# A change to a kernel

A Trainium2 kernel in raw Bass for eight cores. Each change is traced through the code before it is run; then its result is given, and at the end why.

## The inputs

From the reference program:

~~~python
D_MODEL = 1024
BATCH = 8
SEQ = 2048
DEPTH = 4
DEC_BATCH = 128
DEC_SEQ = 4
PAST_LEN = 16384
PAGE_SIZE = 128
N_MIXERS = 2
N_CONV = (DEPTH + 1) // 2
N_POOL = DEPTH // 2
CONV_W = 3
POOL_WINDOWS = (2, 4, 8, 16)
N_POOL_GROUPS = len(POOL_WINDOWS)
POOL_GROUP = D_MODEL // N_POOL_GROUPS
POOL_HIST = max(POOL_WINDOWS) - 1
D_FF = 2816
N_NORMS = 6
EPS = 1e-6
kernel_name = "macaron_conv_pool_hybrid_step"
def setup_inputs(seed: int = 0) -> dict:
    key = jax.random.key(seed)
    ks = jax.random.split(key, 14)
    f32 = jnp.float32
    nrm = lambda k, shape, sc: jax.random.normal(k, shape, f32) * sc
    return {
        "x_prompt": nrm(ks[0], (BATCH, SEQ, D_MODEL), 1.0),
        "x_sample": nrm(ks[1], (DEC_BATCH, DEC_SEQ, D_MODEL), 1.0),
        "state_conv": nrm(ks[2], (N_CONV, DEC_BATCH, CONV_W - 1, D_MODEL), 1.0),
        "state_pool": nrm(ks[3], (N_POOL, DEC_BATCH, POOL_HIST, D_MODEL), 1.0),
        "norm_gains": 1.0 + nrm(ks[4], (DEPTH, N_NORMS, D_MODEL), 0.1),
        "ffn_w_gate": nrm(ks[5], (DEPTH, 2, D_MODEL, D_FF), D_MODEL ** -0.5),
        "ffn_w_up": nrm(ks[6], (DEPTH, 2, D_MODEL, D_FF), D_MODEL ** -0.5),
        "ffn_w_down": nrm(ks[7], (DEPTH, 2, D_FF, D_MODEL), D_FF ** -0.5),
        "conv_w_in": nrm(ks[8], (N_CONV, D_MODEL, 3 * D_MODEL), D_MODEL ** -0.5),
        "conv_kernel": nrm(ks[9], (N_CONV, CONV_W, D_MODEL), CONV_W ** -0.5),
        "conv_w_out": nrm(ks[10], (N_CONV, D_MODEL, D_MODEL), D_MODEL ** -0.5),
        "pool_w_group": nrm(ks[11], (N_POOL, N_POOL_GROUPS, POOL_GROUP, POOL_GROUP), POOL_GROUP ** -0.5),
        "pool_scale": 1.0 + nrm(ks[12], (N_POOL, D_MODEL), 0.1),
    }
~~~

## The kernel

This version passes the check below. Parts that the changes do not touch are left out, as marked.

~~~python
import heapq
import numpy as np
import concourse.bass as bass
import concourse.mybir as mybir
from concourse.bass_utils import run_bass_kernel_spmd
F32 = mybir.dt.float32
BF16 = mybir.dt.bfloat16
AF = mybir.ActivationFunctionType
ALU = mybir.AluOpType
AX = mybir.AxisListType
D = 1024
NCH = 8
NFC = 22
G0 = 16
NPR = 1024
NSS = 8
NTOK = 1056
TS = 352
NTILE = 3
NPASS = 2
PAD = 16
ACW = PAD + TS
EPS = 1e-6
# ... lines 24 to 32 stand in the diff
def c_act(n, sb=False):
    return 0.172 + 0.000833 * n + (0.022 if sb else 0.0)
# ... lines 35 to 41 stand in the diff
class Sched:
    def __init__(self, nc):
        self.nc = nc
        self.ops = []
        self.lastw = {}
        self.readers = {}
        self.sem = {n: nc.alloc_semaphore("s_" + n) for n in ("pe", "act", "dve", "pool")}
# ... lines 49 to 62 left out
    def op(self, eng, fns, cost, reads=(), writes=(), vts=(), prio=0, margin=0.0, dma=None, nbytes=0,
           tbl=None, final=False, wvt=False):
        o = Op()
        o.idx = len(self.ops)
        o.eng = eng
        o.fns = fns if isinstance(fns, list) else [fns]
        o.cost = cost
        o.prio = (prio, o.idx)
        o.margin = margin
        o.tbl = tbl
        o.final = final
        o.dma = (self.dma_sem(dma), nbytes) if dma else None
        deps = {}
        def dep(d, kind):
            if d is not None and d is not o:
                if deps.get(d.idx, "war") == "war":
                    deps[d.idx] = kind
        for r in reads:
            dep(self.lastw.get(r), "raw")
        for w in writes:
            dep(self.lastw.get(w), "waw")
            for q in self.readers.get(w, ()):
                dep(q, "war")
        for r in reads:
            self.readers.setdefault(r, []).append(o)
        for w in writes:
            self.lastw[w] = o
            self.readers[w] = []
        o.valloc = []
        o.vuse = list(vts)
        for v in vts:
            if not self.vt_ops[v]:
# ... lines 95 to 101 stand in the diff
        o.ndep = len(deps)
        for d in deps:
            self.ops[d].succ.append(o)
        o.ready = 0.0
        o.end = None
        o.bank = None
        self.ops.append(o)
# ... lines 109 to 121 left out
    def deadlines(self):
# ... lines 123 to 128 left out
        for o in reversed(self.glob):
            d = due.get(o.idx, t + 50.0)
            end = d + o.cost
            for q in o.succ:
                end = min(end, late[q.idx] - (0.0 if q.eng == o.eng else LAT[o.eng]) - q.margin)
            for i in self.after.get(o.idx, ()):
                end = min(end, late[i] - LAT[o.eng])
# ... lines 136 to 151 left out
    def run(self):
# ... lines 153 to 157 left out
        self.after = {}
# ... lines 159 to 182 left out
        while done < n:
            best = None
            for e in engs:
# ... lines 186 to 191 left out
                while a:
                    pr, i = a[0]
                    o = ops[i]
                    if o.valloc:
# ... lines 196 to 199 left out
                        st = max(free[e], max(banks[b]["t"] for b in bk))
                    else:
                        st = free[e]
# ... lines 203 to 235 left out
            st, e, i, ina = best
# ... lines 237 to 351 left out
    def emit(self, streams, finals):
# ... lines 353 to 355 left out
        class FirstWait:
# ... lines 357 to 359 left out
            def __getattr__(self, name):
# ... lines 361 to 363 left out
                def g(*a, **k):
                    ins = attr(*a, **k)
                    if self._pend is not None and hasattr(ins, "_wait_ge"):
                        s_, v_ = self._pend
                        self._pend = None
                        ins._wait_ge(s_, v_)
# ... lines 370 to 380 left out
        with nc.Block() as block:
# ... lines 382 to 394 left out
            def _(h):
                replay("sp", h)
                for s, v in finals.items():
                    h.wait_ge(sem(s), v)
def build_program():
    nc = bass.Bass("TRN2", target_bir_lowering=False)
    S = Sched(nc)
    TW = NCH * TS
    x_in = nc.dram_tensor("x_in", [NPASS, NTILE, 128, TW], F32, kind="ExternalInput").ap()
    sconv = nc.dram_tensor("sconv", [2, NPASS, 128, NCH * 16], F32, kind="ExternalInput").ap()
    spool = nc.dram_tensor("spool", [2, NPASS, 128, NCH * NSS * 19], F32, kind="ExternalInput").ap()
# ... lines 406 to 410 left out
    params_d = nc.dram_tensor("params", [128, 256], F32, kind="ExternalInput").ap()
    y_o = nc.dram_tensor("y_o", [NPASS, NTILE, 128, TW], F32, kind="ExternalOutput").ap()
    cs_p = nc.dram_tensor("cs_p", [2, 128, NCH * 2], F32, kind="ExternalOutput").ap()
    cs_s = nc.dram_tensor("cs_s", [2, NPASS, 128, NCH * 16], F32, kind="ExternalOutput").ap()
    ps_p = nc.dram_tensor("ps_p", [2, 128, NCH * PAD], F32, kind="ExternalOutput").ap()
    ps_s = nc.dram_tensor("ps_s", [2, NPASS, 128, NCH * NSS * 19], F32, kind="ExternalOutput").ap()
    sb = nc.alloc_sbuf_tensor
    x = [sb(f"x{t}", [128, NCH, TS], F32) for t in range(NTILE)]
    h = [sb(f"h{t}", [128, NCH, TS], BF16) for t in range(NTILE)]
    accb = [sb(f"acc{t}", [128, NCH, ACW], F32) for t in range(NTILE + 1)]
# ... lines 421 to 427 stand in the diff
        return f, w, [("h", t, c) if own else ("sqp", c) for c in range(NCH)]
# ... lines 429 to 435 stand in the diff
    tiny = sb("tiny", [128, 1], F32)
    invc = sb("invc", [128, 4, PAD], F32)
    chist = sb("chist", [128, NCH, 16], F32)
    csamp = sb("csamp", [128, NCH, 16], F32)
    convh = sb("convh", [128, 2, NCH, 2], F32)
    poolh = sb("poolh", [128, 2, NCH, PAD], F32)
    pinit = sb("pinit", [128, 4], F32)
    tmpf = sb("tmpf", [128, 2, PAD], F32)
    wins = sb("wins", [128, 2, 64], F32)
    SCR = 2368
    scr = sb("scr", [128, SCR], F32)
# ... lines 447 to 449 left out
    SPW = NCH * NSS * 19
    winb = [scr[:, SPW + i * 368:SPW + (i + 1) * 368] for i in range(3)]
    CONV_KEYS = [("z", i, k) for i in range(3) for k in ("h", "m", "s", "sh")] + [("tb", i) for i in range(3)]
    POOL_KEYS = ["S0", "S1"] + [("win", i) for i in range(3)]
    banks = [nc.alloc_psum_tensor(f"ps{i}", [128, 512], F32) for i in range(NBANK)]
    def B(v):
        return banks[S.vbank[v]]
# ... lines 457 to 463 stand in the diff
             writes=[("x", 0, c) for c in (2 * i, 2 * i + 1)], dma=f"xs{i}", nbytes=2 * TS * 512, prio=-3)
    S.op("dve", lambda v: v.memset(ones_bf[:], 1.0), 0.2, writes=["ones"])
    S.op("dve", lambda v: v.memset(epst[:], EPS), 0.1, writes=["eps"])
    S.op("dve", lambda v: v.memset(convh[:], 0.0), 0.1, writes=[("convh", 0), ("convh", 1)])
    S.op("dve", lambda v: v.memset(poolh[:], 0.0), 0.3, writes=[("poolh", 0), ("poolh", 1)])
    for g in range(4):
        w = 2 << g
        S.op("pool", lambda v, g=g, w=w: v.memset(invc[:, g, :], 1.0 / w), 0.1, writes=[("invc", g)], prio=-3)
        for i in range(min(w - 1, 15)):
            S.op("pool", lambda v, g=g, i=i: v.memset(invc[:, g, i:i + 1], 1.0 / (i + 1)), 0.1, writes=[("invc", g)], prio=-3)
    gv = params[:, 0:192].rearrange("p (l n c) -> p l n c", l=NLAYER, n=6)
    for n in (1, 5):
# ... lines 476 to 484 stand in the diff
        st["ru"] = (u0 + n) % RG
        k = min(n, RG - u0)
        for i, u, k in ((0, u0, k), (k, 0, n - k)):
            if k:
                S.op("pool", lambda g_, i=i, u=u, k=k: g_.dma_start(out=ring[:, u:u + k, :].rearrange("p a b -> p (a b)"),
                                                                    in_=src[:, i * 256:(i + k) * 256]),
                     0.55, reads=st["behind"], writes=[("ru", u + a) for a in range(k)], dma=f"ring{st['ld'] % 28}", nbytes=k * 65536, prio=-1)
                st["ld"] += 1
# ... lines 493 to 496 left out
    def rk(units, b0, b1):
        return [("ru", u) for u in units[b0 // 2:(b1 + 1) // 2]]
    def role(a, new):
        ks = {"acc": [("acc", a, c) for c in range(NCH)] + [("ah", a)], "g0": [("g0", a, jj) for jj in range(G0)],
              "gc": [("gc", a, u, c) for u in range(2) for c in range(NCH)]}
        S.claim(ks[new], [k for r in ks if r != new for k in ks[r]])
    def piece(n, f, reads, v, vts):
        for b0 in range(0, n, PIECE):
            b1 = min(n, b0 + PIECE)
            def fo(pe, b0=b0, b1=b1):
                for b in range(b0, b1):
                    mm = f(pe, b, b == 0, b == n - 1)
# ... lines 509 to 520 stand in the diff
        def ones_mm(src, lo, hi, first, last, ks):
            def f(pe):
                for c in range(lo, hi):
                    mm = pe.matmul(B(v)[:, 0:TS], lhsT=ones_bf[:], rhs=src[:, c, :], start=(first and c == lo), stop=(last and c == hi - 1))
                return mm
            S.op("pe", f, (hi - lo) * MM, reads=["ones"] + ks, vts=[v], prio=P_STAT, margin=0.6)
        def add(dst, i0, i1, n, reads, writes):
            S.op("dve", lambda v_: v_.tensor_tensor(out=dst, in0=room[:, i0:i0 + n, :], in1=room[:, i1:i1 + n, :], op=ALU.add),
                 c_dve(n * TS), reads=reads, writes=writes, prio=P_CH, margin=0.1)
        if m == 8:
            for c0 in range(0, NCH, step):
                cs = list(range(c0, c0 + step))
# ... lines 533 to 539 stand in the diff
            add(room[:, 0:2, :], 0, 2, 2, fk(0, 4), fk(0, 2))
            srcs(range(4, 6), room[:, 2:4, :], [fk(2, 3), fk(3, 4)])
            add(room[:, 0:2, :], 0, 2, 2, fk(0, 4), fk(0, 2))
            srcs(range(6, 8), room[:, 2:4, :], [fk(2, 3), fk(3, 4)])
            if m == 2:
                add(sqs[q][:], 0, 2, 2, fk(0, 4), qk)
            else:
                add(room[:, 0:2, :], 0, 2, 2, fk(0, 4), fk(0, 2))
                add(sqs[q][:, 0:1, :], 0, 1, 1, fk(0, 2), qk)
            ones_mm(sqs[q], 0, m, True, True, qk)
        stat_finish(t, v)
    def sq_wide(t, src, key, off):
        def s(cs, out, oks):
            c0, n = cs[0], len(cs)
            S.op("act", lambda a: a.activation(out=out[:, 0:n, :], in_=src[:, c0:c0 + n, off:off + TS], func=AF.Square),
                 c_act(n * TS, True), reads=[(key, t, c) for c in cs], writes=sum(oks[0:n], []), prio=P_CH, margin=0.1)
        return s
    def bank_out(t, dc, v, gain, out, oks, sqscale=None, fin=False):
# ... lines 558 to 564 stand in the diff
        S.op("act", lambda a: a.activation(out=accb[a_][:, dc, PAD:ACW], in_=B(v)[:, 0:TS], func=AF.Copy, scale=params[:, gain:gain + 1]),
# ... lines 566 to 584 stand in the diff
        for hf in range(2):
            o = 4 * hf
            ak = [("acc", a_, o + i) for i in range(4)]
            xk = [("x", t, o + i) for i in range(4)]
            S.op("dve", lambda v, o=o: v.tensor_tensor(out=A[:, o:o + 4, PAD:ACW], in0=A[:, o:o + 4, PAD:ACW], in1=r4, op=ALU.mult),
                 c_dve(4 * TS), reads=ak + [("rr", b)], writes=ak, prio=P_CH, margin=0.1)
            S.op("dve", lambda v, o=o: v.tensor_tensor(out=x[t][:, o:o + 4, :], in0=x[t][:, o:o + 4, :],
# ... lines 592 to 598 stand in the diff
        for o, n in ((0, 3), (3, 3), (6, 2)):
            rn = bass.AP(rr[b][:].tensor, rr[b][:].offset, [list(rr[b][:].ap[0]), [0, n], [1, TS]])
            ak = [("acc", a_, o + i) for i in range(n)]
            xk = [("x", t, o + i) for i in range(n)]
            S.op("dve", lambda v, o=o, n=n, rn=rn: v.tensor_tensor(out=A[:, o:o + n, PAD:ACW], in0=A[:, o:o + n, PAD:ACW], in1=rn, op=ALU.mult),
                 c_dve(n * TS), reads=ak + [("rr", b)] + order, writes=ak, prio=P_CH)
            S.op("dve", lambda v, o=o, n=n: v.tensor_tensor(out=x[t][:, o:o + n, :], in0=x[t][:, o:o + n, :], in1=A[:, o:o + n, PAD:ACW], op=ALU.add),
                 c_dve(n * TS), reads=ak + xk, writes=xk, prio=P_CH)
            order = xk
            S.op("sp", lambda e, o=o, n=n: e.dma_start(out=y_o[p, t][:, o * TS:(o + n) * TS],
                                                       in_=x[t][:, o:o + n, :].rearrange("p a b -> p (a b)")), 0.06,
                 reads=xk, dma=f"yl{o}", nbytes=n * TS * 512, final=True)
    later = []
    def gview(t, u, jj):
        a_ = cur[t]
        if jj < G0:
            return accw[a_][:, jj * TS:(jj + 1) * TS], ("g0", a_, jj)
        return gt[u][:, jj - G0, :], ("g", u, jj - G0)
    def ffn_ab(t, u, jj, slot, k1=False):
        q = st["q"] % 3
        st["q"] += 1
        va, vb = S.vt(), S.vt()
        for v, o in ((va, 0), (vb, 8)):
            def fa(pe, v=v, o=o):
                for k in range(NCH):
                    mm = pe.matmul(B(v)[:, 0:TS], lhsT=blk(slot, o + k), rhs=h[t][:, k, :],
                                   start=(k == 0), stop=(k == NCH - 1))
                return mm
            if k1:
# ... lines 628 to 634 stand in the diff
             c_act(TS), writes=[("sa", q)], vts=[va], prio=P_EV, tbl="silu")
        gv_, gk = gview(t, u, jj)
        S.op("dve", lambda v_: v_.tensor_tensor(out=gv_, in0=B(vb)[:, 0:TS], in1=sa[q][:], op=ALU.mult),
             c_dve(TS), reads=[("sa", q)], writes=[gk], vts=[vb], prio=P_EV)
    def ffn_down(t, u, gains, wds, m, fin):
        gs = [gview(t, u, jj) for jj in range(NFC)]
        cur[t], cur[NTILE] = cur[NTILE], cur[t]
        role(cur[t], "acc")
        def half(cs, out, oks):
            for i, dc in enumerate(cs):
                v = S.vt()
                def f1(pe, b, s_, e_, v=v, dc=dc):
                    return pe.matmul(B(v)[:, 0:TS], lhsT=blk(wds[dc], b), rhs=gs[b][0], start=s_, stop=e_)
                piece(NFC, f1, lambda b0, b1, dc=dc: [g[1] for g in gs[b0:b1]] + rk(wds[dc], b0, b1), v, [v])
                bank_out(t, dc, v, gains + dc, out[:, i, :], oks[i], fin=fin)
        norm_stats(t, half, m, step=1 if fin else 4)
# ... lines 651 to 653 left out
    NWARM = 34
    def first_half():
        S.op("act", lambda a: a.activation(out=tiny[:], in_=epst[:], func=AF.Ln), 0.2, reads=["eps"], writes=["tiny"], prio=-3, tbl="lnexp")
        wv = S.vt()
        for i in range(NWARM):
            def wf(pe):
                for _ in range(4):
# ... lines 661 to 671 stand in the diff
                ffn_ab(0, 0, k, slots[k], k == 0)
            if k >= LEAD:
                ffn_ab(1, 0, k - LEAD, slots[k - LEAD], k == LEAD)
        for jj in range(G0):
            ffn_ab(2, 0, jj, slots[jj])
    def ffn(f, finish, m, first=False, extra=None):
        l, n = f // 2, 1 + 4 * (f % 2)
        if first:
            first_half()
            st["ord"] = 1
        else:
            slots = [load_ab(f, jj) for jj in range(G0)]
# ... lines 684 to 690 stand in the diff
        wds = [load_w(wd[f, dc], NFC // 2) for dc in range(NCH)]
        if extra is not None:
            extra()
        for t in range(NTILE):
            u = st["u"] % 2
            st["u"] += 1
            for jj in range(G0, NFC):
                ffn_ab(t, u, jj, slots[jj - G0])
            fin = f == 2 * NLAYER - 1 and m(t) == 8
            if fin:
                S.op("act", lambda a: a.activation(out=tiny[:], in_=epst[:], func=AF.Ln), 0.2, reads=["eps", ("sa", (st["q"] - 1) % 3)],
                     writes=["tiny"], prio=P_EV, tbl="lnexp")
            ffn_down(t, u, gcol(l, n, 0), wds, m(t), fin)
            while later:
                later.pop(0)()
            finish(t)
    def s6(ap):
        return ap.rearrange("p (s k) -> p s k", k=6)
    def s4(ap):
        return ap.rearrange("p (s k) -> p s k", k=4)
    def conv_tile(j, p, t, slots, wos, finish):
        last = p == NPASS - 1
        kcol = lambda k, c: 192 + (j * 3 + k) * 8 + c
        u = st["u"] % 2
        st["u"] += 1
        smp = t == NTILE - 1
        npr = NPR - 2 * TS if smp else TS
        W = npr + (48 if smp else 0)
        sp_ = cur[NTILE]
        def gc(c):
            return accw[sp_][:, (u * NCH + c) * TS:(u * NCH + c + 1) * TS]
        for c in range(NCH):
            iz = st["z"] % 3
            st["z"] += 1
            q = st["q"] % 3
            st["q"] += 1
# ... lines 727 to 744 left out
            if smp:
# ... lines 746 to 748 left out
                S.op("pool", lambda g_, z=z, c=c, npr=npr: g_.tensor_copy(
                    out=s6(z[:, 2 + npr:2 + npr + 48])[:, :, 0:2], in_=chist[:, c, :].rearrange("p (s k) -> p s k", k=2)),
                    0.2, reads=["chist"], writes=[("z", iz, "sh")], prio=P_EV)
                S.op("pool", lambda g_, z=z, c=c, npr=npr: g_.tensor_copy(
                    out=csamp[:, c, :].rearrange("p (s k) -> p s k", k=2), in_=s6(z[:, 2 + npr:2 + npr + 48])[:, :, 4:6]),
                    0.2, reads=zk, writes=[("csamp", c)], prio=P_EV)
            S.op("pool", lambda g_, z=z, c=c, npr=npr: g_.tensor_copy(out=convh[:, j, c, :], in_=z[:, npr:npr + 2]), 0.2,
                 reads=zk, writes=[("convh", j, c)], prio=P_EV)
            k0, k1, k2 = kcol(0, c), kcol(1, c), kcol(2, c)
            S.op("act", lambda a, z=z, t_=t_, W=W, k0=k0: a.activation(out=t_[:, 0:W], in_=z[:, 0:W], func=AF.Copy,
                                                                    scale=params[:, k0:k0 + 1]), c_act(W, True) + 0.09,
                 reads=zk + ["params"], writes=[("tb", iz)], prio=P_EV)
            for kk, off in ((k1, 1), (k2, 2)):
                S.op("dve", lambda v_, z=z, t_=t_, W=W, kk=kk, off=off: v_.scalar_tensor_tensor(
                    out=t_[:, 0:W], in0=z[:, off:off + W], scalar=params[:, kk:kk + 1], in1=t_[:, 0:W],
                    op0=ALU.mult, op1=ALU.add), c_dve(W), reads=zk + [("tb", iz)], writes=[("tb", iz)], prio=P_EV)
            S.op("dve", lambda v_, t_=t_, vb=vb, npr=npr, u=u, c=c: v_.tensor_tensor(
                out=gc(c)[:, 0:npr], in0=B(vb)[:, 0:npr], in1=t_[:, 0:npr], op=ALU.mult), c_dve(npr),
                reads=[("tb", iz)], writes=[("gc", sp_, u, c)], vts=[vb], prio=P_EV)
            if smp:
                S.op("dve", lambda v_, t_=t_, vb=vb, npr=npr, u=u, c=c: v_.tensor_tensor(
                    out=s4(gc(c)[:, npr:TS]), in0=s4(B(vb)[:, npr:TS]), in1=s6(t_[:, npr + 2:npr + 50])[:, :, 0:4], op=ALU.mult),
                    0.2, reads=[("tb", iz)], writes=[("gc", sp_, u, c)], vts=[vb], prio=P_EV)
        if smp:
            S.op("sp", lambda e: e.dma_start(out=cs_s[j, p], in_=csamp[:].rearrange("p a b -> p (a b)")), 0.06,
                 reads=[("csamp", c) for c in range(NCH)], dma="cs_s", nbytes=65536, final=True)
            if last:
                S.op("sp", lambda e: e.dma_start(out=cs_p[j], in_=convh[:, j].rearrange("p a b -> p (a b)")), 0.06,
                     reads=[("convh", j, c) for c in range(NCH)], dma="cs_p", nbytes=8192, final=True)
        def half(cs, out, oks):
            for i, dc in enumerate(cs):
                v = S.vt()
                def fw(pe, v=v, dc=dc):
                    for cc in range(NCH):
                        mm = pe.matmul(B(v)[:, 0:TS], lhsT=blk(wos[dc], cc), rhs=gc(cc),
                                       start=(cc == 0), stop=(cc == NCH - 1))
                    return mm
                gk = [("gc", sp_, u, cc) for cc in range(NCH)]
                S.op("pe", fw, NCH * MM, reads=gk + rk(wos[dc], 0, 8), vts=[v])
                bank_out(t, dc, v, gcol(2 * j, 3, dc), out[:, i, :], oks[i])
        norm_stats(t, half, M1)
        finish(t)
    def conv_mixer(l, p, finish):
# ... lines 792 to 798 stand in the diff
        role(cur[NTILE], "gc")
        for t in range(NTILE):
            conv_tile(j, p, t, slots, wos, finish)
    def pool_prep(l, p):
        j = l // 2
        S.claim(POOL_KEYS, CONV_KEYS)
        S.op("sp", lambda e: e.dma_start(out=scr[:, 0:SPW], in_=spool[j, p]), 0.06,
             writes=["S0", "S1"],
             dma="spool", nbytes=SPW * 512)
    def pool_tile(l, p, t, wpool, finish):
        j = l // 2
        last = p == NPASS - 1
        smp = t == NTILE - 1
        npr = NPR - 2 * TS if smp else TS
        a_ = cur[t]
        A = accb[a_]
        Sv = scr[:, 0:SPW].rearrange("p (a b) -> p a b", b=19)
        S.op("act", lambda a: a.activation(out=A[:, :, 0:PAD], in_=poolh[:, j], func=AF.Copy), 0.35,
             reads=[("poolh", j)], writes=[("ah", a_)], prio=P_CH)
        S.op("act", lambda a: a.activation(out=poolh[:, j], in_=A[:, :, npr:npr + PAD], func=AF.Copy), 0.35,
             reads=[("acc", a_, c) for c in range(NCH)], writes=[("poolh", j)], prio=P_CH)
        if smp:
            S.op("act", lambda a: a.activation(
                out=scr[:, 0:SPW].rearrange("p (c s k) -> p c s k", c=NCH, k=19)[:, :, :, 15:19],
                in_=A[:, :, PAD + npr:ACW].rearrange("p c (s k) -> p c s k", k=4), func=AF.Copy),
                 0.5, reads=[("acc", a_, c) for c in range(NCH)] + ["S0"], writes=["S1"], prio=P_CH)
            S.op("sp", lambda e: e.dma_start(out=ps_s[j, p], in_=scr[:, 0:SPW]), 0.06, reads=["S0", "S1"], dma="ps_s",
                 nbytes=SPW * 512, final=True)
            if last:
                S.op("sp", lambda e: e.dma_start(out=ps_p[j], in_=poolh[:, j].rearrange("p a b -> p (a b)")), 0.06,
                     reads=[("poolh", j)], dma="ps_p", nbytes=65536, final=True)
        for g in range(4):
            w = 2 << g
            if g >= 2:
                S.op("dve", lambda v_, g=g, w=w: v_.tensor_reduce(out=pinit[:, 2 * g - 4:2 * g - 2], in_=A[:, 2 * g:2 * g + 2, PAD - w:PAD],
# ... lines 834 to 847 stand in the diff
                    w2 = winb[k2_]
                    S.op("pool", lambda v_, w2=w2, c=c: v_.tensor_tensor(out=w2[:, 0:npr + 2], in0=A[:, c, PAD - 2:PAD + npr],
                                                                         in1=A[:, c, PAD - 3:PAD - 1 + npr], op=ALU.add),
                         c_pool(npr), reads=uk, writes=[("win", k2_)], prio=P_CH)
                    S.op("pool", lambda v_, w2=w2, win=win: v_.tensor_tensor(out=win[:, 0:npr], in0=w2[:, 2:2 + npr],
                                                                             in1=w2[:, 0:npr], op=ALU.add),
                         c_pool(npr), reads=[("win", k2_)], writes=[("win", k)], prio=P_CH)
                else:
# ... lines 856 to 862 stand in the diff
                    out=h[t][:, c, o0:npr], in0=win[:, o0:npr], scalar=1.0 / w, in1=A[:, c, PAD + o0:PAD + npr],
                    op0=ALU.mult, op1=ALU.subtract), c_dve(npr), reads=uk + [("win", k)], writes=[("h", t, c)],
                    prio=P_CH, margin=0.1)
                if first:
                    S.op("dve", lambda v_, win=win, g=g, c=c: v_.tensor_tensor(out=tmpf[:, c % 2, :], in0=win[:, 0:PAD], in1=invc[:, g, :], op=ALU.mult),
                         0.2, reads=[("win", k), ("invc", g)], writes=[("tmpf", c % 2)], prio=P_CH)
                    S.op("dve", lambda v_, c=c: v_.tensor_tensor(out=h[t][:, c, 0:PAD], in0=tmpf[:, c % 2, :], in1=A[:, c, PAD:2 * PAD], op=ALU.subtract),
                         0.2, reads=[("tmpf", c % 2)] + uk, writes=[("h", t, c)], prio=P_CH)
            if smp:
                a0 = scr[:, g * 2 * NSS * 19:(g + 1) * 2 * NSS * 19]
                S.op("dve", lambda v_, g=g, w=w, a0=a0: v_.tensor_reduce(
                    out=wins[:, g % 2, :].rearrange("p (a b) -> p a b", b=4), in_=win_view(a0, w), axis=AX.X, op=ALU.add),
# ... lines 875 to 880 stand in the diff
                        reads=[("wins", g % 2), "S0", "S1"], writes=[("h", t, c)], prio=P_CH)
        def half(cs, out, oks):
            for i, dc in enumerate(cs):
                v = S.vt()
                g = dc // 2
                def fp(pe, v=v, dc=dc, g=g):
                    for cc in range(2):
                        o_ = (g * 2 + cc) * 2 + dc % 2
                        mm = pe.matmul(B(v)[:, 0:TS], lhsT=blk(wpool, o_), rhs=h[t][:, 2 * g + cc, :], start=(cc == 0), stop=(cc == 1))
# ... lines 890 to 897 stand in the diff
        return bass.AP(base.tensor, base.offset, [list(base.ap[0]), [19, 2 * NSS], [1, 4], [1, w]])
    def load_x(p, t, eng, parts, behind=(), prio=-2):
        n = NCH // parts
        for i in range(parts):
            S.op(eng, lambda e, i=i: e.dma_start(out=x[t][:, n * i:n * i + n, :].rearrange("p a b -> p (a b)"),
                                                 in_=x_in[p, t][:, n * i * TS:(i + 1) * n * TS]), 0.55 if eng == "pool" else 0.06, reads=behind,
                 writes=[("x", t, c) for c in range(n * i, n * i + n)], dma=f"x{eng}{t}{i}", nbytes=n * TS * 512, prio=(prio if behind else -1) if eng == "pool" else 0)
    def store_y(p, t):
        for hf in range(2):
            S.op("sp", lambda e, hf=hf: e.dma_start(out=y_o[p, t][:, hf * 4 * TS:(hf + 1) * 4 * TS],
                                                    in_=x[t][:, 4 * hf:4 * hf + 4, :].rearrange("p a b -> p (a b)")), 0.06,
                 reads=[("x", t, c) for c in range(4 * hf, 4 * hf + 4)], dma=f"y{t}{hf}", nbytes=4 * TS * 512, final=True)
    for p in range(NPASS):
        for l in range(NLAYER):
            conv = l % 2 == 0
            if not conv:
                pool_prep(l, p)
# ... lines 915 to 926 stand in the diff
                    return
                postnorm(t)
                if l + 1 < NLAYER:
                    prenorm(l + 1, 0, t, M1)
                else:
                    store_y(p, t)
# ... lines 933 to 939 stand in the diff
                conv_mixer(l, p, fin2)
            last = p == NPASS - 1 and l == NLAYER - 1
            ffn(2 * l + 1, fin3, lambda t, last=last: 8 if last and t == NTILE - 1 else M1)
    S.plan(PLAN)
    S.finish()
    nc._sched = S
# ... lines 946 to 966 left out
def make_inputs(x_prompt, x_sample, state_conv, state_pool, norm_gains, ffn_w_gate, ffn_w_up, ffn_w_down,
# ... lines 968 to 971 left out
    shared["params"] = build_params(f(norm_gains), f(conv_kernel), f(pool_scale))
    in_maps = []
    for i in range(N_CORES):
        xin = np.empty((NPASS, NTILE, 128, NCH, TS), np.float32)
        sc = np.empty((2, NPASS, 128, NCH, NSS, 2), np.float32)
        sp = np.zeros((2, NPASS, 128, NCH, NSS, 19), np.float32)
        for p in range(NPASS):
            b0 = i * 16 + p * NSS
            tok = np.concatenate([x_prompt[i, p * NPR:(p + 1) * NPR], x_sample[b0:b0 + NSS].reshape(NSS * 4, D)], 0)
# ... lines 981 to 1014 left out
~~~

## The check

Each version is built for the chip and then run in the instruction-level simulator with its race detector on. The run must end, and the outputs must be finite and agree with the reference within bounds. A version can fail by a data race, a semaphore race, a deadlock, NaN or inf, wrong values, a read of memory that it has not written, or a refusal by the build. The simulator fills memory that was never written with NaN and refuses most reads of bytes that still belong to an earlier tile.

## Change 1, to the kernel above

~~~diff
--- before.py
+++ after.py
@@ -24,9 +24,12 @@
 N_CORES = 8
 PLAN = 4
 PIECE = 11
-M1, MP1, MP2, MP3, MP4 = 1, 8, 8, 8, 1
+M1 = 1
+MP = ((8, 8, 8), (8, 8, 8), (8, 8, 8), (1, 1, 1))
+WIDE = ((0, 0, 0), (0, 0, 0))
+COPY = (0, 0, 0)
 NLAYER = 4
-RG = 150
+RG = 149
 NBANK = 8
 LAT = {"pe": 0.22, "act": 0.10, "dve": 0.10, "pool": 0.12, "sp": 0.05}
 MM = 0.1490
@@ -35,7 +38,7 @@
 def c_dve(n):
     return 0.150 + 0.001042 * n
 def c_pool(n):
-    return 0.190 + 0.00217 * n
+    return 0.200 + 0.0023 * n
 class Op:
     __slots__ = ("eng", "fns", "cost", "prio", "deps", "succ", "ndep", "ready", "end", "dma", "valloc",
                  "vuse", "bank", "margin", "tbl", "tok", "final", "idx", "clock", "deps0", "key")
@@ -95,7 +98,8 @@
                 o.valloc.append(v)
             else:
                 for q in self.vt_ops[v]:
-                    dep(q, "raw" if q.eng == "pe" or wvt else "war")
+                    if wvt or q.eng == "pe":
+                        dep(q, "raw")
             self.vt_ops[v].append(o)
         o.deps = deps
         o.succ = []
@@ -421,7 +425,7 @@
     accw = [a[:].rearrange("p a b -> p (a b)").bitcast(BF16) for a in accb]
     cur = list(range(NTILE)) + [NTILE]
     sqp = sb("sqp", [128, 4, TS], F32)
-    sqs = [sb(f"sqs{i}", [128, 2, TS], BF16) for i in range(2)]
+    sqs = [sb(f"sqs{i}", [128, 1, TS], BF16) for i in range(3)]
     def sq_room(t, own):
         f = h[t][:].rearrange("p a b -> p (a b)").bitcast(F32).rearrange("p (a b) -> p a b", b=TS) if own else sqp[:]
         w = h[t][:] if own else sqp[:].rearrange("p a b -> p (a b)").bitcast(BF16).rearrange("p (a b) -> p a b", b=TS)
@@ -429,7 +433,7 @@
     gt = [sb(f"gt{i}", [128, NFC - G0, TS], BF16) for i in range(2)]
     ring = sb("ring", [128, RG, 256], BF16)
     sa = [sb(f"sa{i}", [128, TS], F32) for i in range(3)]
-    rr = [sb(f"rr{i}", [128, TS], F32) for i in range(2)]
+    rr = [sb(f"rr{i}", [128, TS], F32) for i in range(NTILE)]
     params = sb("params_sb", [128, 272], F32)
     ones_bf = sb("ones_bf", [128, 128], BF16)
     epst = sb("epst", [128, 1], F32)
@@ -457,7 +461,7 @@
     def gcol(l, n, c):
         return (l * 6 + n) * 8 + c
     P_STAT, P_EV, P_CH = -2, 0, 1
-    S.op("sp", lambda e: e.dma_start(out=params[:, 0:256], in_=params_d), 0.43, writes=["params0"], dma="params", nbytes=131072)
+    S.op("sp", lambda e: e.dma_start(out=params[:, 0:256], in_=params_d), 0.43, writes=["params0"], dma="params", nbytes=131072, prio=-4)
     for i in range(4):
         S.op("sp", lambda e, i=i: e.dma_start(out=x[0][:, 2 * i:2 * i + 2, :].rearrange("p a b -> p (a b)"),
                                               in_=x_in[0, 0][:, 2 * i * TS:(2 * i + 2) * TS]), 0.43,
@@ -476,9 +480,11 @@
         S.op("dve", lambda v, n=n: v.tensor_scalar(out=gv[:, :, n, :], in0=gv[:, :, n, :], scalar1=0.5, scalar2=None, op0=ALU.mult),
              0.2, reads=["params0"], writes=["params"])
     for j in range(2):
+        S.op("dve", lambda v, j=j: v.tensor_scalar(out=params[:, 240 + j * 8:242 + j * 8], in0=params[:, 240 + j * 8:242 + j * 8], scalar1=0.5,
+                                                   scalar2=None, op0=ALU.mult), 0.1, reads=["params0"], writes=["params"])
         S.op("dve", lambda v, j=j: v.tensor_tensor(out=params[:, 256 + j * 8:264 + j * 8], in0=params[:, 240 + j * 8:248 + j * 8],
-                                                   in1=gv[:, 2 * j + 1, 3, :], op=ALU.mult), 0.2, reads=["params0"], writes=["params"])
-    st = {"ru": 0, "ld": 0, "q": 0, "u": 0, "z": 0, "w": 0, "sqs": 0, "behind": [("x", 0, 2)], "ord": 1}
+                                                   in1=gv[:, 2 * j + 1, 3, :], op=ALU.mult), 0.2, reads=["params", "params0"], writes=["params"])
+    st = {"ru": 0, "ld": 0, "q": 0, "u": 0, "z": 0, "w": 0, "sqs": 0, "behind": [("invc", g) for g in range(4)], "ord": 1}
     def load_w(src, n):
         u0 = st["ru"]
         units = [(u0 + i) % RG for i in range(n)]
@@ -509,12 +515,12 @@
                 return mm
             S.op("pe", fo, (b1 - b0) * MM, reads=reads(b0, b1), vts=[v])
     def stat_finish(t, v):
-        b = t % 2
+        b = t
         S.op("act", [lambda a: a.activation(out=B(v)[:, 0:TS], in_=B(v)[:, 0:TS], func=AF.Ln, scale=1.0 / D, bias=epst[:, 0:1]),
                      lambda a: a.activation(out=rr[b][:], in_=B(v)[:, 0:TS], func=AF.Exp, scale=-0.5)],
              2 * c_act(TS) + 0.15, reads=["eps"], writes=[("rr", b)], vts=[v], prio=P_CH, margin=0.2, tbl="lnexp", wvt=True)
     def norm_stats(t, srcs, m, own=True, step=4):
-        b = t % 2
+        b = t
         v = S.vt(stat=True)
         room, room8, keys = sq_room(t, own)
         fk = lambda lo, hi: keys[2 * lo:2 * hi]
@@ -533,7 +539,7 @@
                 srcs(cs, room8[:, c0:c0 + step, :], [[keys[c]] for c in cs])
                 ones_mm(room8, c0, c0 + step, c0 == 0, c0 + step == NCH, [keys[c] for c in cs])
         else:
-            q = st["sqs"] % 2
+            q = st["sqs"] % 3
             st["sqs"] += 1
             qk = [("sqs", q)]
             srcs(range(4), room, [fk(i, i + 1) for i in range(4)])
@@ -558,7 +564,8 @@
         sc = dict(scale=params[:, sqscale:sqscale + 1]) if sqscale is not None else {}
         a_ = cur[t]
         if fin:
-            S.op("act", lambda a: a.activation(out=out, in_=B(v)[:, 0:TS], func=AF.Square), c_act(TS), writes=oks, vts=[v], prio=P_EV)
+            S.op("act", lambda a: a.activation(out=out, in_=B(v)[:, 0:TS], func=AF.Square, **sc), c_act(TS) + (0.09 if sc else 0.0),
+                 reads=["params"] if sc else [], writes=oks, vts=[v], prio=P_EV)
             S.op("dve", lambda d: d.tensor_scalar(out=accb[a_][:, dc, PAD:ACW], in0=B(v)[:, 0:TS], scalar1=params[:, gain:gain + 1], scalar2=None,
                                                   op0=ALU.mult), c_dve(TS), reads=["params"], writes=[("acc", a_, dc)], vts=[v], prio=P_EV)
             return
@@ -566,19 +573,31 @@
              c_act(TS) + 0.09, reads=["params"], writes=[("acc", a_, dc)], vts=[v], prio=P_EV)
         S.op("act", lambda a: a.activation(out=out, in_=B(v)[:, 0:TS], func=AF.Square, **sc),
              c_act(TS) + (0.09 if sc else 0.0), reads=["params"], writes=oks, vts=[v], prio=P_EV)
-    def prenorm(l, n, t, m, to_u=False, step=4):
-        b = t % 2
+    def prenorm(l, n, t, m, to_u=False, step=4, wide=False):
+        b = t
         norm_stats(t, sq_wide(t, x[t], "x", 0), m, step=step)
         a_ = cur[t]
+        if wide:
+            for c in range(NCH):
+                g = gcol(l, n, c)
+                S.op("act", lambda a, c=c, g=g: a.activation(out=accb[a_][:, c, PAD:ACW], in_=x[t][:, c, :], func=AF.Copy, scale=params[:, g:g + 1]),
+                     c_act(TS, True) + 0.07, reads=["params", ("x", t, c)], writes=[("acc", a_, c)], prio=P_CH, margin=0.1)
+            r4 = bass.AP(rr[b][:].tensor, rr[b][:].offset, [list(rr[b][:].ap[0]), [0, 4], [1, TS]])
+            for o in (0, 4):
+                dst = accb[a_][:, o:o + 4, PAD:ACW] if to_u else h[t][:, o:o + 4, :]
+                S.op("dve", lambda v, o=o, dst=dst: v.tensor_tensor(out=dst, in0=accb[a_][:, o:o + 4, PAD:ACW], in1=r4, op=ALU.mult),
+                     c_dve(4 * TS), reads=[("acc", a_, c) for c in range(o, o + 4)] + [("rr", b)],
+                     writes=[("acc", a_, c) if to_u else ("h", t, c) for c in range(o, o + 4)], prio=P_CH, margin=0.1)
+            return
         for c in range(NCH):
             g = gcol(l, n, c)
             dst = accb[a_][:, c, PAD:ACW] if to_u else h[t][:, c, :]
             S.op("dve", lambda v, c=c, g=g, dst=dst: v.scalar_tensor_tensor(
                 out=dst, in0=x[t][:, c, :], scalar=params[:, g:g + 1], in1=rr[b][:], op0=ALU.mult, op1=ALU.mult),
-                c_dve(TS) + 0.02, reads=[("x", t, c), ("rr", b), "params"], writes=[("acc", a_, c) if to_u else ("h", t, c)],
+                c_dve(TS) + (0.18 if to_u else 0.06), reads=[("x", t, c), ("rr", b), "params"], writes=[("acc", a_, c) if to_u else ("h", t, c)],
                 prio=P_CH, margin=0.1)
     def postnorm(t):
-        b = t % 2
+        b = t
         a_ = cur[t]
         A = accb[a_]
         r4 = bass.AP(rr[b][:].tensor, rr[b][:].offset, [list(rr[b][:].ap[0]), [0, 4], [1, TS]])
@@ -592,7 +611,7 @@
                                                        in1=A[:, o:o + 4, PAD:ACW], op=ALU.add),
                  c_dve(4 * TS), reads=ak + xk, writes=xk, prio=P_CH, margin=0.1)
     def last_out(p, t):
-        b = t % 2
+        b = t
         a_ = cur[t]
         A = accb[a_]
         order = []
@@ -628,7 +647,7 @@
                 for k in range(NCH):
                     S.op("pe", lambda pe, v=v, o=o, k=k: pe.matmul(B(v)[:, 0:TS], lhsT=blk(slot, o + k), rhs=h[t][:, k, :],
                                                                    start=(k == 0), stop=(k == NCH - 1)),
-                         MM, reads=[("h", t, k)] + rk(slot, o + k, o + k + 1), vts=[v])
+                         MM, reads=[("h", t, k)] + rk(slot, o + k, o + k + 1), writes=["main_order"] if st["ord"] else [], vts=[v])
                 continue
             S.op("pe", fa, NCH * MM, reads=[("h", t, k) for k in range(NCH)] + rk(slot, o, o + 8), writes=["main_order"] if st["ord"] else [], vts=[v])
         S.op("act", lambda a: a.activation(out=sa[q][:], in_=B(va)[:, 0:TS], func=AF.Silu),
@@ -661,11 +680,11 @@
                     mm = pe.matmul(B(wv)[:, 0:128], lhsT=ones_bf[:], rhs=ones_bf[:], start=True, stop=True)
                 return mm
             S.op("pe", wf, 0.36, reads=["ones"], vts=[wv], prio=20)
-        load_x(0, 1, "pool", 4, [("x", 0, 2)])
+        load_x(0, 1, "pool", 2, st["behind"])
         slots = [load_w(wab[0, 0][:, 0:1024], 4) + load_w(wab[0, 0][:, 1024:2048], 4)] + [load_ab(0, jj) for jj in range(1, G0)]
-        load_x(0, 2, "pool", 2, [("x", 0, 2)], -1)
+        load_x(0, 2, "pool", 2, st["behind"], -1)
         prenorm(0, 0, 0, 8, step=2)
-        prenorm(0, 0, 1, 8, step=2)
+        prenorm(0, 0, 1, 8, step=4)
         prenorm(0, 0, 2, M1)
         for k in range(G0 + LEAD):
             if k < G0:
@@ -684,7 +703,7 @@
             for t in range(NTILE):
                 role(cur[t], "g0")
                 for jj in range(G0):
-                    ffn_ab(t, 0, jj, slots[jj])
+                    ffn_ab(t, 0, jj, slots[jj], jj == 0 and f % 2 == 1)
                 while later:
                     later.pop(0)()
         slots = [load_ab(f, jj) for jj in range(G0, NFC)]
@@ -792,7 +811,7 @@
         j = l // 2
         last = p == NPASS - 1
         S.claim(CONV_KEYS, POOL_KEYS)
-        S.op("sp", lambda e: e.dma_start(out=chist[:].rearrange("p a b -> p (a b)"), in_=sconv[j, p]), 0.06,
+        S.op("sp", lambda e: e.dma_start(out=chist[:].rearrange("p a b -> p (a b)"), in_=sconv[j, p]), 0.06, reads=[("x", 1, 7)] if p == j == 0 else [],
              writes=["chist"], dma="chist", nbytes=65536)
         slots = [load_w(wci[j, c], 12) for c in range(NCH)]
         wos = [load_w(wco[j, dc], 4) for dc in range(NCH)]
@@ -834,14 +853,20 @@
                                                                  axis=AX.X, op=ALU.add), 0.2,
                      reads=[("ah", a_)], writes=[("pinit", g)], prio=P_CH)
             for c in (2 * g, 2 * g + 1):
-                k = st["w"] % 3
-                st["w"] += 1
-                win = winb[k]
+                if g:
+                    k = st["w"] % 3
+                    st["w"] += 1
+                    win = winb[k]
                 uk = [("acc", a_, c), ("ah", a_)]
                 if g == 0:
-                    S.op("pool", lambda v_, win=win, c=c: v_.tensor_tensor(out=win[:, 0:npr], in0=A[:, c, PAD:PAD + npr],
-                                                                           in1=A[:, c, PAD - 1:PAD - 1 + npr], op=ALU.add),
-                         c_pool(npr), reads=uk, writes=[("win", k)], prio=P_CH)
+                    S.op("pool", lambda v_, c=c: v_.tensor_tensor(out=h[t][:, c, 0:npr], in0=A[:, c, PAD - 1:PAD - 1 + npr],
+                                                                  in1=A[:, c, PAD:PAD + npr], op=ALU.subtract),
+                         c_pool(npr), reads=uk, writes=[("h", t, c)], prio=P_CH)
+                    if p == 0 and t == 0:
+                        S.op("pool", lambda v_, c=c: v_.tensor_tensor(out=h[t][:, c, 0:1], in0=A[:, c, PAD:PAD + 1],
+                                                                      in1=A[:, c, PAD:PAD + 1], op=ALU.subtract),
+                             0.2, reads=uk, writes=[("h", t, c)], prio=P_CH)
+                    continue
                 elif g == 1:
                     k2_ = st["w"] % 3
                     st["w"] += 1
@@ -856,7 +881,7 @@
                     S.op("dve", lambda v_, win=win, c=c, w=w: v_.tensor_tensor_scan(
                         out=win[:, 0:npr], data0=A[:, c, PAD:PAD + npr], data1=A[:, c, PAD - w:PAD - w + npr],
                         initial=pinit[:, c - 4:c - 3], op0=ALU.add, op1=ALU.subtract),
-                        0.15 + 0.0021 * npr, reads=uk + [("pinit", g)], writes=[("win", k)], prio=P_CH)
+                        0.15 + 0.0024 * npr, reads=uk + [("pinit", g)], writes=[("win", k)], prio=P_CH)
                 first = p == 0 and t == 0
                 o0 = PAD if first else 0
                 S.op("dve", lambda v_, win=win, c=c, w=w, o0=o0: v_.scalar_tensor_tensor(
@@ -875,6 +900,12 @@
                     0.15 + 0.00105 * 64 * w, reads=["S0", "S1"], writes=[("wins", g % 2)], prio=P_CH)
                 for cc in range(2):
                     c = 2 * g + cc
+                    if g == 0:
+                        S.op("dve", lambda v_, w=w, c=c, cc=cc: v_.scalar_tensor_tensor(
+                            out=s4(h[t][:, c, npr:TS]), in0=Sv[:, c * NSS:(c + 1) * NSS, 15:19], scalar=-2.0,
+                            in1=s4(wins[:, 0, cc * 32:cc * 32 + 32]), op0=ALU.mult, op1=ALU.add), 0.2,
+                            reads=[("wins", 0), "S0", "S1"], writes=[("h", t, c)], prio=P_CH)
+                        continue
                     S.op("dve", lambda v_, g=g, w=w, c=c, cc=cc: v_.scalar_tensor_tensor(
                         out=s4(h[t][:, c, npr:TS]), in0=s4(wins[:, g % 2, cc * 32:cc * 32 + 32]), scalar=1.0 / w,
                         in1=Sv[:, c * NSS:(c + 1) * NSS, 15:19], op0=ALU.mult, op1=ALU.subtract), 0.2,
@@ -890,8 +921,8 @@
                     return mm
                 hk = [("h", t, 2 * g), ("h", t, 2 * g + 1)]
                 S.op("pe", fp, 2 * MM, reads=hk + rk(wpool, g * 4, g * 4 + 4), writes=["pool_order"], vts=[v], prio=P_STAT, margin=0.6)
-                bank_out(t, dc, v, 256 + j * 8 + dc, out[:, i, :], oks[i], 240 + j * 8 + dc)
-        norm_stats(t, half, MP3, own=False)
+                bank_out(t, dc, v, 256 + j * 8 + dc, out[:, i, :], oks[i], 240 + j * 8 + dc, fin=COPY[t])
+        norm_stats(t, half, MP[2][t], own=False)
         finish(t)
     def win_view(a0, w):
         base = a0[:, 15 - w + 1:15 - w + 2]
@@ -915,12 +946,12 @@
             wpool = []
             def fin1(t, l=l, p=p, conv=conv, wpool=wpool):
                 postnorm(t)
-                prenorm(l, 2, t, M1 if conv else MP2, to_u=not conv)
+                prenorm(l, 2, t, M1 if conv else MP[1][t], to_u=not conv, wide=not conv and WIDE[0][t])
                 if not conv:
                     pool_tile(l, p, t, wpool, fin2)
             def fin2(t, l=l, conv=conv):
                 postnorm(t)
-                prenorm(l, 4, t, M1 if conv else MP4)
+                prenorm(l, 4, t, M1 if conv else MP[3][t], wide=not conv and WIDE[1][t])
             def fin3(t, l=l, p=p):
                 if p == NPASS - 1 and l == NLAYER - 1 and t == NTILE - 1:
                     last_out(p, t)
@@ -933,7 +964,7 @@
                     if p + 1 < NPASS:
                         load_x(p + 1, t, "sp", 2)
                         later.append(lambda t=t: prenorm(0, 0, t, M1))
-            ffn(2 * l, fin1, lambda t, conv=conv: M1 if conv else MP1, p == 0 and l == 0,
+            ffn(2 * l, fin1, lambda t, conv=conv: M1 if conv else MP[0][t], p == 0 and l == 0,
                 None if conv else lambda l=l, wpool=wpool: wpool.extend(load_w(wpl[l // 2], 8)))
             st["behind"] = []
             if conv:
~~~

### Trace

1. Hunks in order.
- Constants: MP replaces MP1..MP4 with the same values per tile; WIDE and COPY all zero; RG 150 to 149.
- c_pool: cost only.
- Sched.op: the "war" edge between users of one virtual PSUM tile v is dropped; only "raw" remains, for wvt or a pe predecessor.
- sqs: 2×[128,2,TS] becomes 3×[128,1,TS]; rr: 2 becomes 3 buffers.
- params DMA: prio -4.
- New dve op halves params columns 240+8j..241+8j; the product op also reads "params"; st["behind"] becomes the invc keys.
- stat_finish, norm_stats, prenorm, postnorm, last_out: b = t; sqs index % 3.
- bank_out fin branch: optional scale.
- prenorm: wide branch, costs.
- ffn_ab k1: writes "main_order".
- first_half: x tile 1 in 2 parts behind invc, step 4.
- ffn: k1 for jj 0 of odd f.
- chist DMA reads ("x",1,7) once.
- pool_tile g 0: h written directly by pool; scan cost; sample part of g 0.
- bank_out fin=COPY[t]; MP lookups.

2. Dropped edge. Before: `dep(q, "raw" if q.eng == "pe" or wvt else "war")`. After: `if wvt or q.eng == "pe": dep(q, "raw")`. Three cases lose an edge: pe after a non-pe user, act after act, dve after act. Each is tested on all users of vts.

3. pe after non-pe. In ffn_ab, ffn_down, conv half, pool half and norm_stats every matmul on v is recorded before the first act or dve user. The warm-up tile wv has only pe users. No matmul follows a reader within one v, so this case is empty. Bank reuse between different v goes through valloc, in lines left out and not in the diff.

4. act after act. Non-fin bank_out: Copy reads `B(v)[:, 0:TS]`, then Square reads the same. Both are reads from one engine, both keep the raw edge to the matmuls. stat_finish writes B(v) in place, with `wvt=True`, so it keeps every edge. The two conv readers of vb are both dve reads. These are harmless.

5. dve after act. Does any v have users on both engines? In ffn_ab act uses va and dve uses vb: separate tiles. In bank_out the fin branch has `S.op("act", ... in_=B(v)[:, 0:TS], func=AF.Square ...  writes=oks, vts=[v])` followed by `S.op("dve", ... in0=B(v)[:, 0:TS] ... writes=[("acc", a_, dc)], vts=[v])`. Same bank, all 128 partitions, columns 0:352.

6. Is that branch reached? Through pool_tile, `fin=COPY[t]` is 0 for every t. Through ffn: `fin = f == 2 * NLAYER - 1 and m(t) == 8`. f = 7 at l = 3, and m is `8 if last and t == NTILE - 1 else M1`. So p = 1, l = 3, t = 2 gives fin True. norm_stats runs with step=1, calling half for dc = 0..7, each with a fresh v and two pieces (0:11, 11:22).

7. Edges for dc = 0. vt_ops[v] = [pe piece 0, pe piece 1]. The act Square: raw on both pieces; reads [] as sc is empty; writes [("h",2,0)]. The dve op: vt_ops now also holds the act op, whose eng is "act" and wvt is False, so no edge. Its other keys are "params" (last written at start) and ("acc", a_, 0), which the Square does not touch. Both ops become ready on completion of piece 1. Before the change the "war" edge put the dve read behind the Square.

8. Indirect order? For dc = 0, act Square feeds ones_mm on pe (reads ("h",2,0)); dve's tensor_scalar for dc = 0 depends on nothing downstream of it. For dc = 4 and dc = 7 the picture repeats: the dve op needs only its own pieces. Previous dve work (gating, earlier dc) gives no wait on this Square, since it is issued after the same pe event. The conversion of deps into waits is left out, but it is unchanged by the diff and has no edge to convert. The Trainium skill, PSUM — Partial Sum Buffer, states that two different engines on one bank and quadrant at once raise a collision, a ScalarE read against a VectorE read included, with wrong data for the readers. Eight unordered act/dve read pairs on one bank result. The conv lines 727 to 744 are left out; further pairs there cannot be seen.

9. sqs shape. Index `st["sqs"] % 3` runs 0,1,2 over three buffers. `add(sqs[q][:], 0, 2, 2, ...)` needs two rows, but only for m == 2; m takes values 1 and 8. For m = 1, `sqs[q][:, 0:1, :]` and ones_mm(…, 0, 1) read row 0 only. In range.

10. rr with b = t: indices 0..2, three buffers, key ("rr", b) written by stat_finish before each reader. Closed by `range(NTILE)`.

11. Space per partition: sqs 2×1408 = 2816 becomes 3×704 = 2112 (−704); rr +1408; ring −512. Net +192 bytes. The total is not summed here. RG 149: the wrap split `k = min(n, RG - u0)` handles any RG. Live peak for down phase: 6×8 + 8×11 = 136 units, plus 8 for wpool = 144; first group 16×8 = 128; conv 96 + 32 = 128. All below 149.

12. params. The halving op reads "params0" (DMA) and writes "params"; the product reads "params", so it follows. Columns 240+8j, 241+8j are pool_scale for dc 0, 1, which is group 0. Column 256+8j+dc then carries 0.5·scale·gain, and sqscale 240+8j+dc carries 0.5·scale.

13. g 0 arithmetic. Old h = (u[i]+u[i−1])/2 − u[i] = (u[i−1] − u[i])/2. New h = u[i−1] − u[i], and the matmul output for dc 0,1 uses only h chunks 0,1, scaled by the halved columns. First token: old 1·u − u = 0; new u − u = 0, written after by waw on ("h",t,c). Samples: −2·S + wins = 2·(wins/2 − S). Consistent. GpSimd operands are SBUF only; uk includes ("ah", a_) for column PAD−1. The `continue` skips only the per-c tail; `if smp` still runs.

14. behind. invc keys are written by pool memsets at start; the loads only read them. x tile 1 in 2 parts writes ("x",1,0..3), ("x",1,4..7), matching step 4 squares. ("x",1,7) on chist adds one wait on an op recorded earlier, so no cycle. "main_order" adds waw among pe ops in program order only. The wide branch is dead code with WIDE zero.

15. Weighing. Numerics, shapes and space changes close in steps 9 to 14. The edge removed in step 2 leaves ScalarE and VectorE reading one PSUM bank with nothing between them in the last tile's final down projection, on every schedule. The remaining doubt is whether unseen scheduler lines serialise bank users. Forecast: a PSUM bank conflict reported as a data race.

Verdict before the run: it fails with a data race (chance of passing: 27 in 100).

### Result

The version failed with a data race.

~~~text
PsumBankConflict: PSUM bank conflict (core 0): Activation READ(ps1) and the earlier DVE READ(ps1) both use PSUM bank 1, partitions 0-31, and nothing orders them: the earlier instruction is DVE instruction #3011 and engine Activation is only synchronized with DVE instructions through #3010.
Prior Instruction I-37684 : DVE TensorScalarPtr wait:S[s_pe]>=3927 out=[dt.float32@acc2_set+16:[[2944, 128], [1, 352]]] in=[dt.float32@ps1_set:[[512, 128], [1, 352]], dt.float32@params_sb_set+184:[[272, 128], [1, 1]]] op0=AluOpType.mult reverse0=False op1=AluOpType.bypass reverse1=False apply_transpose=False is_tensor_scalar_addr=False is_scalar_tensor_tensor=False is_tensor_tensor_scan=False negate_second_output=False  update:S[s_dve]++1
Current Instruction I-33469 : ACT Activation wait:S[s_pe]>=3927 out=[dt.bfloat16@h2_set:[[2816, 128], [1, 352]]] in=[dt.float32@ps1_set:[[512, 128], [1, 352]], 0, 1, 0] func=ActivationFunctionType.Square  update:S[s_act]++1
~~~

## Trying a fix

Step 7 found this fault. Bank ps1 is B(v): DVE #3011 is the fin branch's tensor_scalar into acc2, Activation I-33469 its Square into h2. Both wait only for s_pe 3927. The rule in Sched.op must again order users of one v on different engines, which covers every caller.

~~~diff
--- before.py
+++ after.py
@@ -99,6 +99,6 @@
             else:
                 for q in self.vt_ops[v]:
-                    if wvt or q.eng == "pe":
-                        dep(q, "raw")
+                    if wvt or q.eng == "pe" or q.eng != eng:
+                        dep(q, "raw" if q.eng == "pe" or wvt else "war")
             self.vt_ops[v].append(o)
         o.deps = deps
~~~

The DVE tensor_scalar again depends on the Square through a war edge, the kind that the passing version turned into a wait. Readers on one engine stay without an edge, as the change wanted. No space is added, and every edge points to an earlier recorded op, so no cycle arises. The remaining risk is a later fault hidden behind this one, in the last tile or in the output values; steps 9 to 13 speak against it. Chance of passing: 88 in 100.

The patched version passed the check.

The run confirms that an edge between ScalarE and VectorE users of one `v` cures the fault, and that the rest of the change passes the check; it was not run on a chip. The patch gives up the overlap of the two reads, which the shared bank forbids, and leaves the edges within one engine dropped. That these edges become waits was a guess at left-out lines, which the pass bears out. No other printed place needs mending.

## Why change 1 failed

The rule that decides the case comes from the Trainium skill, PSUM — Partial Sum Buffer: two engines may not use one bank and quadrant at once, reads included. Before the change, the "war" kind in `dep(q, "raw" if q.eng == "pe" or wvt else "war")` put the VectorE read behind the Square.

On a chip the result would be at risk (not run): the page reports status 1004 and mostly wrong data for overlapping ScalarE and VectorE reads.

The trace in hindsight. Steps 5 to 8 decided it, with the right pair and tile. Step 2 is false in "Three cases lose an edge": it leaves out dve after dve and act after dve. Step 4 covered the first of these (the conv reads of `vb`); the second appears in no printed line. Step 8 rested on left-out lines for turning deps into waits, step 3 for bank reuse and for the conv matmuls in lines 727 to 744, step 11 for the unit count of `load_ab`; step 11 left the space total open, which step 15 nevertheless counts as closed. The message settles step 15's doubt: nothing unseen serialises these two reads. The patched version passed, which settles steps 9 to 14 and the dropped same-engine edges for the simulator. The message does not name the other seven pairs.

To carry over. When a scheduler change drops edges between users of one PSUM tile, list every tile that two different engines read or write, rarely taken branches included, and check that a semaphore still orders the two accesses.
